# A change to a kernel

A Trainium2 kernel in Tile. Each change is traced through the code before it is run; then its result is given, and at the end why.

## The inputs

From the reference program:

~~~python
D_MODEL = 1024
BATCH = 1
SEQ = 2048
DEPTH = 1
HEAD_DIM = 64
N_ATTN_HEADS = 12
ATTN_WIDTH = N_ATTN_HEADS * HEAD_DIM
N_FOURIER_GROUPS = 4
FOURIER_GROUP_DIM = 64
FOURIER_WIDTH = N_FOURIER_GROUPS * FOURIER_GROUP_DIM
MIX_WIDTH = ATTN_WIDTH + FOURIER_WIDTH
IN_PROJ_WIDTH = 3 * ATTN_WIDTH + FOURIER_WIDTH
DILATED_PATTERNS = ((128, 1), (512, 4), (2048, 16))
N_REL_BUCKETS = 32
REL_MAX_DISTANCE = 1024
D_FF = 2816
CONV_WIDTH = 3
EPS = 1e-6
NEG_INF = -1e30
kernel_name = "hymba_dilated_fnet_convglu_block"
_first_inputs = setup_inputs
_narrow_inputs = setup_inputs
~~~

The reference program's inputs, by name, type and shape:

~~~text
x: float32 [1, 2048, 1024]
norm_mix_gain: float32 [1, 1024]
w_in: float32 [1, 1024, 2560]
attn_out_gain: float32 [1, 768]
rel_bias_table: float32 [32, 12]
fourier_w: float32 [1, 4, 64, 64]
fourier_b: float32 [1, 4, 64]
fourier_out_gain: float32 [1, 256]
w_out: float32 [1, 1024, 1024]
norm_ffn_gain: float32 [1, 1024]
w_gate: float32 [1, 1024, 2816]
w_val: float32 [1, 1024, 2816]
conv_w: float32 [1, 3, 2816]
conv_b: float32 [1, 2816]
w_down: float32 [1, 2816, 1024]
final_norm_gain: float32 [1024]
~~~

## The kernel

This version passes the check below. Parts that the changes do not touch are left out, as marked.

~~~python
import math
from contextlib import ExitStack
import numpy as np
import concourse.bass as bass
import concourse.tile as tile
import concourse.bass_isa as bass_isa
from concourse import mybir
F32 = mybir.dt.float32
F16 = mybir.dt.float16
BF16 = mybir.dt.bfloat16
I32 = mybir.dt.int32
AF = mybir.ActivationFunctionType
OP = mybir.AluOpType
# ... lines 14 to 16 left out
S = 2048
D = 1024
NH = 12
HD = 64
NP = NH // 2
KT = D // 128
AW = NH * HD
FW = 256
DFF = 2816
NF = DFF // 128
EPS = 1e-6
NEG = -1e30
IN_W = 3 * AW + FW
VW = 2 * (HD + 1)
RW = HD + 2
# ... lines 32 to 34 left out
def _shape_constants():
    import jax.numpy as jnp
    nb, max_exact, far = 16, 8, 1024
# ... lines 38 to 40 left out
    for b, (_, d) in enumerate(BRANCHES):
# ... lines 42 to 58 left out
    hi = tw.astype(np.float16)
# ... lines 60 to 74 left out
def sub(ap, off, dims):
    return bass.AP(tensor=ap.tensor, offset=ap.offset + off, ap=dims)
class Block:
    def __init__(self, tc, io, dbg=None, pairs=NP, stop=None):
        self.tc, self.nc, self.io = tc, tc.nc, io
        self.dbg = dbg or {}
        self.pairs = pairs
# ... lines 82 to 95 left out
    def split(self, hi, lo, src, scale):
        nc = self.nc
        nc.scalar.activation(hi, src, AF.Copy, scale=scale)
        nc.vector.scalar_tensor_tensor(lo, src, scale, hi, op0=OP.mult, op1=OP.subtract)
    def split_w(self, hi, lo, src, scale):
        nc = self.nc
        nc.vector.tensor_scalar(src, src, scale, None, op0=OP.mult)
        nc.scalar.activation(hi, src, AF.Copy)
        nc.gpsimd.tensor_tensor(lo, src, hi, op=OP.subtract)
    def rstd(self, ss, dim, name, unit2=None):
# ... lines 106 to 108 left out
        if unit2 is None:
# ... lines 110 to 123 left out
    def rsqrt(self, r, v, name):
# ... lines 125 to 130 left out
        for _ in range(3):
            tt(t, r, r, op=OP.mult)
            tt(t, t, v, op=OP.mult)
            nc.vector.scalar_tensor_tensor(r, t, 1.5, r, op0=OP.add, op1=OP.mult)
    def mm3(self, out, lh, ll, rh, rl, first, last):
        t = self.nc.tensor
        t.matmul(out, lh, rh, start=first, stop=False)
# ... lines 138 to 144 stand in the diff
            ec = ctx.enter_context
            self.const = ec(tc.tile_pool(name="const", bufs=1))
            self.dram = ec(tc.tile_pool(name="dram", bufs=1, space=DRAM))
            with self.pool("smK", 1) as self.small:
                self.consts()
            self.attn_d = self.dram.tile([S, AW], F32, name="attn_d")
            self.four_d = self.dram.tile([S, FW], F32, name="four_d")
            self.x2_d = self.dram.tile([S, D], F32, name="x2_d")
            with ExitStack() as mid:
                ec = mid.enter_context
                self.wst = ec(self.pool("wst", 2))
                with self.pool("smA", 3) as self.small:
                    self.mixer()
                if self.stop in ("attn", "mixer"):
                    nc.sync.dma_start(self.out_ap, self.attn_d[:, :self.pairs * 128] if self.stop == "attn" else self.four_d)
                    self.wp.release()
                    return
                self.small = ec(self.pool("smB", 3))
                self.A0 = ec(self.pool("ga", 1)).tile([128, 7, 2, 4, 128], F16, name="A0")
                self.h2T = ec(self.pool("h2", 1)).tile([128, 2, KT, S], F16, name="h2T")
                self.out_proj()
                if self.stop == "x2":
                    nc.sync.dma_start(self.out_ap, self.x2_d)
# ... lines 168 to 171 left out
    def pool(self, name, bufs, space=None, **kw):
        if space is None:
            return self.tc.tile_pool(name=name, bufs=bufs, reuse_waits="tile", **kw)
        return self.tc.tile_pool(name=name, bufs=bufs, space=space, reuse_waits="tile", **kw)
    def consts(self):
        nc, io, c = self.nc, self.io, self.const
        self.eye = c.tile([128, 128], F32, name="eye")
        nc.sync.dma_start(self.eye, io["c_eye"])
        rp = self.tc.alloc_tile_pool(name="rows", bufs=1, side="right", reuse_waits="tile")
        rows = rp.tile([128, 128], F32, name="rows")
        nc.vector.memset(rows, 0.0)
        for r0, n, key, off in ((R_MIX, 8, "norm_mix_gain", 0), (R_ATT, 6, "attn_out_gain", 0),
                                (R_FOU, 2, "fourier_out_gain", 0), (R_FFN, 8, "norm_ffn_gain", 0),
                                (R_CW, 3 * NF, "conv_w", 0), (R_CB, NF, "conv_b", 0)):
            nc.scalar.dma_start(rows[r0:r0 + n], sub(io[key], off, [[128, n], [1, 128]]))
# ... lines 187 to 191 left out
        rp.release()
        vec = self.vec
        gm = c.tile([128, 4], F32, name="gm")
        for j, (a, b) in enumerate(((R_MIX, R_ATT), (R_ATT, R_FOU), (R_FOU, R_FFN), (R_FFN, R_CW))):
# ... lines 196 to 208 left out
    def load_w(self, src, col, width, row_w, kts, tag, up=13, split_pool=None, name=None):
        nc = self.nc
        st = self.wst.tile([128, kts, width], F32, name="wst_" + tag)
        nc.sync.dma_start(st, sub(src, col, [[row_w, 128], [128 * row_w, kts], [1, width]]))
        am = self.small.tile([128, 1], F32, name="am_" + tag)
        nc.vector.tensor_reduce(am, st.rearrange("p k n -> p (k n)"), axis=AX, op=OP.max, apply_absolute_value=True)
        s, inv = self.pow2(am, up, "w" + tag)
        w = split_pool.tile([128, 2, kts, width], F16, name=name or "w_" + tag)
        self.split_w(w[:, 0], w[:, 1], st, s[:, 0:1])
        return w, inv
    def to_T(self, rows_of, dst, kt0, kts, gcol, mk, n_t0, n_t):
        nc = self.nc
        for k in range(kts):
            t = mk()
            for j in range(n_t):
                nc.tensor.transpose(t[:, j * 128:(j + 1) * 128], rows_of[j][:, k * 128:(k + 1) * 128], self.eye)
            sl = slice(n_t0 * 128, (n_t0 + n_t) * 128)
            self.split(dst[:, 0, kt0 + k, sl], dst[:, 1, kt0 + k, sl], t[:, :n_t * 128],
                       self.gs[:, gcol + k:gcol + k + 1])
# ... lines 228 to 233 stand in the diff
            hT = tc.alloc_tile_pool(name="hT", bufs=1, side="right", reuse_waits="tile")
            self.hT = hT.tile([128, 2, KT, S], F16, name="hT")
            self.qkp = ec(self.pool("qkp", 1))
            with self.pool("pv", 1) as pv, self.pool("fu", 1) as fu, self.pool("psS", 1, PSUM) as self.ps:
                self.mm_bufs, self.fu = 8, fu
                wv = self.load_w(io["w_in"], 2 * AW, 256, IN_W, KT, "v", split_pool=pv)
                with self.pool("xr", 1, side="right") as xr:
                    self.x_chunk(xr, 0)
                    wf, finv = self.load_w(io["w_in"], 3 * AW, FW, IN_W, KT, "v", split_pool=xr, name="wf")
                    self.finv = self.const.tile([128, 1], F32, name="finv")
# ... lines 244 to 249 stand in the diff
                            self.x_chunk(xr, c)
                            self.values(pv, wv, 0, range(2 * c, 2 * c + 2))
# ... lines 252 to 258 stand in the diff
                with self.pool("fg", 1, side="right") as fg:
                    v1 = self.v_units(pv, 1)
                    self.fourier(fg, uT, self.finv, v1)
                    for u in v1:
                        u()
# ... lines 264 to 292 stand in the diff
        nc, io, c = self.nc, self.io, self.const
        if True:
            hot = bv.tile([32, 1152], F32, name="hot")
            nc.scalar.dma_start(hot, io["c_hot"])
            tab = bv.tile([32, NH], F32, name="tab")
            nc.scalar.dma_start(tab, io["rel_bias_table"])
            mk = bv.tile([NH, 1152], F32, name="mk")
            nc.scalar.dma_start(mk, sub(io["c_mask"], 0, [[0, NH], [1, 1152]]))
            out = bv.tile([NH, 1152], F32, name="bvo")
            for j in range(3):
                t = self.mmtile()
                sl = slice(j * 384, (j + 1) * 384)
                nc.tensor.matmul(t[:NH, :384], tab, hot[:, sl], start=True, stop=True)
                nc.vector.tensor_tensor(out[:, sl], t[:NH, :384], mk[:, sl], op=OP.add)
# ... lines 307 to 310 left out
            self.spread_bias(0)
    def spread_bias(self, p):
        if p < self.pairs:
            self.dma(self.bias_d[p], sub(self.bias_1, p * 6 * 384, [[0, 128], [1, 6 * 384]]))
    def x_chunk(self, xr, c):
        nc, io = self.nc, self.io
        rows = []
        for j in range(4):
            r0 = (4 * c + j) * 128
            x = xr.tile([128, D], F32, name="x", bufs=5)
            nc.sync.dma_start(x, sub(io["x"], r0 * D, [[D, 128], [1, D]]))
            sq = xr.tile([128, D], BF16, name="sq", bufs=1)
            ss = self.small.tile([128, 1], F32, name="xss")
            nc.scalar.activation(sq, x, AF.Square, accum_out=ss)
            r = self.rstd(ss, D, "xr")
            nc.vector.tensor_scalar(x, x, r, None, op0=OP.mult)
            rows.append(x)
        self.to_T(rows, self.hT, 0, KT, R_MIX, self.mmtile, 4 * c, 4)
    def v_units(self, pv, j):
        wv = self.load_w(self.io["w_in"], 2 * AW + 256 * j, 256, IN_W, KT, "v", split_pool=pv)
        for t2 in range(S // 256):
            yield lambda t2=t2: self.values(pv, wv, j, range(t2, t2 + 1))
    def values(self, pv, wv, j, t2s):
        nc, io, hT = self.nc, self.io, self.hT
# ... lines 335 to 339 left out
        for t2 in t2s:
            o = self.mmtile()
            for a in range(2):
                tok = slice((2 * t2 + a) * 128, (2 * t2 + a + 1) * 128)
                for k in range(KT):
                    self.mm3(o[:, a * 256:(a + 1) * 256], hT[:, 0, k, tok], hT[:, 1, k, tok],
                             w[:, 0, k], w[:, 1, k], k == 0, k == KT - 1)
            v = pv.tile([128, 2, 4, VW], F16, name="vrow", bufs=2)
            nc.gpsimd.memset(v[:, :, :, HD:HD + 1], 1.0)
            nc.gpsimd.memset(v[:, :, :, VW - 1:VW], 0.0)
            for a in range(2):
                oa = o[:, a * 256:(a + 1) * 256].rearrange("p (h d) -> p h d", d=HD)
                self.split(v[:, a, :, 0:HD], v[:, a, :, HD + 1:VW - 1], oa, 2.0 ** -19)
# ... lines 353 to 370 stand in the diff
        nc.vector.tensor_scalar(t, t, self.ginv[:, 0:1], 2.0 ** 38 / 8, op0=OP.mult, op1=OP.mult)
# ... lines 372 to 461 stand in the diff
                R = at.tile([128, 4, 2, RW], F32, name="R0", bufs=7)
                groups = []
                for g in range(2):
# ... lines 465 to 475 stand in the diff
                groups = []
                for g in range(2):
                    tiles = [(4, rho, 2 * g), (4, rho, 2 * g + 1 if g == 0 else "edge")]
                    groups += [(tiles, h, 2 * g, g == 1 and h == 1) for h in range(2)]
                yield R, groups, lambda R=R, rho=rho: self.rows_dma(R, self.acc_d[1], p * S * 2 * RW, 2 * RW, 4, rho,
                                                                    0, slice(0, 3), 3, out=True)
        else:
            for g in range(4):
                R = at.tile([128, 4, 2, RW], F32, name="R", bufs=3)
                tiles = [(16, 4 * g + j, None) for j in range(4)]
# ... lines 486 to 501 stand in the diff
            st, fin = self.pipe.pop(0)
            if st:
# ... lines 504 to 530 stand in the diff
        w = w or row
        L = S // d
        parts = [(slice(0, 128), full, [[d * row, 128], [128 * d * row, full.stop - full.start], [1, w]],
                  (64 + 128 * m0) * d + r)]
        if edge is not None:
            e = slice(edge, edge + 1)
            parts += [(slice(0, 64), e, [[d * row, 64], [1, w]], r),
                      (slice(64, 128), e, [[d * row, 64], [1, w]], (L - 64) * d + r)]
        for pp, tt, dims, tok in parts:
            v = R[pp, tt]
            v = v.rearrange("p t h r -> p t (h r)") if len(dims) == 3 else v.rearrange("p t h r -> p (t h r)")
            m = sub(dst, base + tok * row, dims)
            if out:
# ... lines 544 to 550 stand in the diff
        nk = L // 128
        hs = slice(h * 64, h * 64 + 64)
        def seq(r, j0, n):
            return slice(r + j0 * d, r + (j0 + n - 1) * d + 1, d)
        plan, o = [], 0
        for (_, r, m) in tiles:
            if m is None:
                plan.append((o, 128, 0, [(slice(0, 128), seq(r, 0, 128), seq(r, 0, 128), [r])]))
                o += 128
            elif m == "edge":
                plan.append((o, 128, 64,
                             [(slice(0, 64), seq(r, 0, 64), seq(r, 0, 128), [r * nk]),
                              (slice(64, 128), seq(r, L - 64, 64), seq(r, L - 128, 128), [r * nk + nk - 1])]))
                o += 128
            else:
                plan.append((o, 256, 0,
                             [(slice(0, 128), seq(r, 64 + 128 * m, 128), seq(r, 128 * m, 256),
# ... lines 568 to 574 stand in the diff
            for (o, wd, _, pieces) in plan:
                for (pp, qs, ks, _) in pieces:
                    nc.tensor.matmul(s_ps[pp, o:o + wd], Tq[:, h, qs], Kd[:, h, ks], start=True, stop=False)
                    nc.tensor.matmul(s_ps[pp, o:o + wd], Tq[hs, h, qs], Kl[hs, ks], start=False, stop=True)
            s_sb = at.tile([128, 512], F32, name="s_sb", bufs=4)
            for j, (o, wd, bc, _) in enumerate(plan):
                nm = R[:, t0 + j, h, RW - 1:RW]
                nc.vector.tensor_tensor_reduce(s_sb[:, o:o + wd], s_ps[:, o:o + wd], bias[:, h, bc:bc + wd],
                                               alpha[:, 1:2], 3.0e38, OP.add, OP.min, nm)
            keep["p"] = s_sb
        def expo():
            s_sb = keep["p"]
            for j, (o, wd, _, _) in enumerate(plan):
                nm = R[:, t0 + j, h, RW - 1:RW]
                nc.scalar.activation(s_sb[:, o:o + wd], s_sb[:, o:o + wd], AF.Exp, scale=-1.0, bias=nm)
        def turn():
            pt = ps.tile([128, 512], F32, name="pt", bufs=2)
            for o in range(0, tot, 128):
                nc.tensor.transpose(pt[:, o:o + 128], keep["p"][:, o:o + 128], self.eye)
            pT = at.tile([128, 2, 512], F16, name="pT", bufs=2)
            nc.scalar.activation(pT[:, 0, :tot], pt[:, :tot], AF.Copy, scale=2.0 ** 14)
            keep["pt"], keep["pT"] = pt, pT
        def rest():
            pt, pT = keep["pt"], keep["pT"]
            nc.vector.scalar_tensor_tensor(pT[:, 1, :tot], pt[:, :tot], 2.0 ** 14, pT[:, 0, :tot],
                                           op0=OP.mult, op1=OP.subtract)
        def sums():
            pT = keep["pT"]
            for j0 in range(0, len(plan), 2):
                av = ps.tile([128, 512], F32, name="av", bufs=2)
                for j in range(2):
                    o, wd, _, pieces = plan[j0 + j]
                    a = j * (HD + 1)
                    for (pp, _, _, blocks) in pieces:
                        for i, n in enumerate(blocks):
                            c = slice(o + i * 128 + pp.start, o + i * 128 + pp.stop)
                            d = av[pp, a:a + HD + 1]
                            self.mm3(d, pT[:, 0, c], pT[:, 1, c], vb[:, n, h, :HD + 1], vb[:, n, h, HD + 1:],
                                     i == 0, i == len(blocks) - 1)
                nc.scalar.activation(R[:, t0 + j0:t0 + j0 + 2, h, :HD + 1],
                                     av[:, :2 * (HD + 1)].rearrange("p (j v) -> p j v", j=2), AF.Copy)
        return scores, expo, turn, rest, sums
    def merge(self, p, q4, Rs, eng):
        nc, at, sm = self.nc, self.at, self.small
        V = [R.rearrange("p t h r -> p (t h) r") for R in Rs]
        nm = [v[:, :, RW - 1] for v in V]
        mn = sm.tile([128, 8], F32, name="mn")
        nc.vector.tensor_tensor(mn, nm[0], nm[1], op=OP.min)
        nc.vector.tensor_tensor(mn, mn, nm[2], op=OP.min)
        e = sm.tile([128, 3, 8], F32, name="mg_e")
        for i in range(3):
            nc.vector.tensor_tensor(e[:, i], mn, nm[i], op=OP.subtract)
        nc.scalar.activation(e, e, AF.Exp)
        el = sm.tile([128, 3, 8], F32, name="mg_l")
        for i in range(3):
            nc.vector.tensor_tensor(el[:, i], e[:, i], V[i][:, :, HD], op=OP.mult)
        nc.vector.tensor_tensor(el[:, 0], el[:, 0], el[:, 1], op=OP.add)
        nc.vector.tensor_tensor(el[:, 0], el[:, 0], el[:, 2], op=OP.add)
        rc = sm.tile([128, 8], F32, name="mg_r")
        nc.vector.reciprocal(rc, el[:, 0])
        nc.vector.tensor_scalar(rc, rc, self.v_inv[p // 2], None, op0=OP.mult)
        nc.vector.tensor_tensor(e, e, rc[:, None, :].to_broadcast([128, 3, 8]), op=OP.mult)
        m = at.tile([128, 8, HD], F32, name="mo", bufs=2)
        for i in range(3):
            dst = m if i == 0 else V[i][:, :, :HD]
# ... lines 640 to 647 stand in the diff
            o = self.mmtile()
            for k in range(KT):
                js = slice(j * 128, (j + 1) * 128)
                self.mm3(o, wf[:, 0, k, js], wf[:, 1, k, js], self.hT[:, 0, k, sl], self.hT[:, 1, k, sl],
                         k == 0, k == KT - 1)
            self.split(uT[j][:, 0, sl], uT[j][:, 1, sl], o, 2.0 ** -19)
    def channel_map(self, xr):
        nc, io, sm = self.nc, self.io, self.small
# ... lines 656 to 659 left out
        for g in range(4):
            q = slice((g % 2) * 64, (g % 2) * 64 + 64)
            nc.sync.dma_start(wb[q, g // 2, q], sub(io["fourier_w"], g * 4096, [[64, 64], [1, 64]]))
        cwf = xr.tile([128, 2, 2, 128], F32, name="cwf")
        for j in range(2):
            o = self.mmtile()
# ... lines 666 to 671 left out
        cw = self.fu.tile([128, 2, 2, 2, 128], F16, name="cw")
# ... lines 673 to 675 left out
    def fourier(self, fp, uT, inv, fill):
        nc, io, sm = self.nc, self.io, self.small
# ... lines 678 to 683 left out
        nc.vector.tensor_scalar(self.kap[:, 1:2], self.kap[:, 1:2], math.sqrt(S * 64.0), None, op0=OP.mult)
        nc.vector.tensor_scalar(kp, kp, 1.0 / math.sqrt(S * 64.0), None, op0=OP.mult)
        nc.vector.tensor_tensor(self.kap[:, 2:3], kp, kp, op=OP.mult)
        G = fp.tile([128, 16, 256], F32, name="G")
        X = [G[:, r] for r in range(9)]
        Y = [None] + [G[:, 8 + r] for r in range(1, 8)]
        def residue(r, n):
            tw = fp.tile([128, 2, 2, 128], F16, name="tw", bufs=2)
            nc.scalar.dma_start(tw, io["c_dft"][:, r])
            o = self.mmtile()
            ov = o.rearrange("p (k j n) -> p k j n", k=2, j=2)
            tok = slice(r, S - 15 + r, 16)
            for j in range(2):
                self.mm3(ov[:, :, j], uT[j][:, 0, tok], uT[j][:, 1, tok], cw[:, 0, j], cw[:, 1, j], True, True)
            z = fp.tile([128, 2, 768], F16, name="z", bufs=2)
            self.split(z[:, 0, 256:], z[:, 1, 256:], o, 2.0 ** -20)
            nc.vector.tensor_scalar(z[:, :, :256], z[:, :, 512:], -1.0, None, op0=OP.mult)
            g = self.mmtile()
            self.mm3(g[:, :n], tw[:, 0, 0], tw[:, 0, 1], z[:, 0, 256:256 + n], z[:, 1, 256:256 + n], True, False)
            self.mm3(g[:, :n], tw[:, 1, 0], tw[:, 1, 1], z[:, 0, :n], z[:, 1, :n], False, True)
            return g
        A, B = OP.add, OP.subtract
        tt = nc.vector.tensor_tensor
        for r in range(8):
            u = next(fill, None)
# ... lines 709 to 721 left out
    def dft16(self, fp, X, Y):
        nc, io = self.nc, self.io
# ... lines 724 to 744 left out
        def put(s1, u, v, op):
            o = fp.tile([128, 256], F32, name="fo", bufs=2)
            tt(o, u, v, op=op)
            nc.sync.dma_start(sub(self.four_d, s1 * 128 * FW, [[FW, 128], [1, FW]]), o)
# ... lines 749 to 756 left out
        put(0, E[0], e, A)
        put(8, E[0], e, B)
# ... lines 759 to 795 left out
    def out_weights(self, fp):
        nc, io, sm = self.nc, self.io, self.small
        self.wo_d = self.dram.tile([128, 2, KT, D], F16, name="wo_d")
        self.wo_c = self.const.tile([128, 2], F32, name="wo_c")
        for n in range(2):
            st, am = [], sm.tile([128, 2], F32, name="am_o")
            for i in range(2):
                t = self.wst.tile([128, KT, 256], F32, name="wst_v")
                nc.sync.dma_start(t, sub(io["w_out"], n * 512 + i * 256, [[D, 128], [128 * D, KT], [1, 256]]))
                nc.vector.tensor_reduce(am[:, i:i + 1], t.rearrange("p k n -> p (k n)"), axis=AX, op=OP.max,
                                        apply_absolute_value=True)
                st.append(t)
# ... lines 808 to 810 left out
            for i in range(2):
                w = fp.tile([128, 2, KT, 256], F16, name="wo_s")
                self.split_w(w[:, 0], w[:, 1], st[i], s[:, 0:1])
                for x in range(2):
                    nc.sync.dma_start(self.wo_d[:, x, :, n * 512 + i * 256:n * 512 + (i + 1) * 256], w[:, x])
    def fourier_out(self):
# ... lines 817 to 823 stand in the diff
            if i == 0:
                stat[g] = sm.tile([128, 8], F32, name="fss")
            t = self.wp.tile([128, AW], F32, name="mrow", bufs=4)[:, :512].rearrange("p (j n) -> p j n", j=2)
            self.dma(t, sub(self.four_d, (8 * g + 2 * i) * 128 * FW, [[FW, 128], [128 * FW, 2], [1, FW]]))
            for j in range(2):
                sq = self.wp.tile([128, AW], F32, name="fo", bufs=2)
                nc.scalar.activation(sq[:, :FW], t[:, j], AF.Square, accum_out=stat[g][:, 2 * i + j:2 * i + j + 1])
                rows[8 * g + 2 * i + j] = t[:, j]
        def norm(g):
# ... lines 833 to 835 left out
            r = sm.tile([128, 8], F32, name="frs")
            self.rsqrt(r, ss, "frs")
            nc.vector.tensor_scalar(r, r, self.kap[:, 0:1], None, op0=OP.mult)
            for i in range(8):
# ... lines 840 to 859 stand in the diff
                nc.gpsimd.tensor_tensor(x, x, e, op=OP.add)
# ... lines 861 to 867 stand in the diff
        for c in range(4):
            if c == 2:
                yield lambda: norm(1)
                self.wo = self.wp.tile([128, 2, 6, D], F16, name="wo")
                self.dma(self.wo, self.wo_d[:, :, :6])
            for k in range(2):
                yield lambda c=c, k=k: turn(c, k)
            for t in range(4 * c, 4 * c + 4):
                for n in range(2):
                    yield lambda t=t, n=n: part(t, n)
            if c == 1:
                for i in range(4):
                    load(1, i)
    def tok_dma(self, t, i, dst, w, out=False):
        parts = [(slice(0, 128), 128 * i - 64)] if i else [(slice(0, 64), 0), (slice(64, 128), S - 64)]
        for pp, r0 in parts:
            d = sub(dst, r0 * w, [[w, pp.stop - pp.start], [1, w]])
            a, b = (d, t[pp]) if out else (t[pp], d)
            self.dma(a, b)
    def load_rows(self, c):
        self.rows[c] = [self.wp.tile([128, AW], F32, name="mrow", bufs=4) for _ in range(4)]
        for j in range(4):
            self.tok_dma(self.rows[c][j], 4 * c + j, self.attn_d, AW)
    def turn_rows(self, c, mk):
        nc, sm, rows = self.nc, self.small, self.rows[c]
        ss = sm.tile([128, 4], F32, name="mss")
        for j in range(4):
            sq = self.wp.tile([128, AW], F32, name="fo", bufs=2)
            nc.scalar.activation(sq, rows[j], AF.Square, accum_out=ss[:, j:j + 1])
        nc.vector.tensor_scalar(ss, ss, 1.0 / AW, EPS, op0=OP.mult, op1=OP.add)
        r = sm.tile([128, 4], F32, name="mrs")
        self.rsqrt(r, ss, "mrs")
        for j in range(4):
            nc.vector.tensor_scalar(rows[j], rows[j], r[:, j:j + 1], None, op0=OP.mult)
        self.mTs[c] = self.wp.tile([128, 2, 6, 512], F16, name="mT", bufs=2)
        self.to_T(rows, self.mTs[c], 0, 6, R_ATT, mk, 0, 4)
    def out_proj(self):
        tc, nc, io, sm = self.tc, self.nc, self.io, self.small
        with ExitStack() as ctx:
# ... lines 907 to 911 left out
            def project(c, j):
                mT = mTs[c]
                x = op.tile([128, D], F32, name="x2", bufs=2)
                self.tok_dma(x, 4 * c + j, self.x2_d, D)
                js = slice(j * 128, (j + 1) * 128)
                for n in range(2):
                    ns = slice(n * 512, (n + 1) * 512)
                    o = ps.tile([128, 512], F32, name="o", bufs=4)
                    for k in range(6):
                        self.mm3(o, mT[:, 0, k, js], mT[:, 1, k, js], w[:, 0, k, ns], w[:, 1, k, ns], k == 0, k == 5)
                    nc.vector.scalar_tensor_tensor(x[:, ns], o, self.wo_c[:, n:n + 1], x[:, ns], op0=OP.mult, op1=OP.add)
                self.tok_dma(x, 4 * c + j, self.x2_d, D, out=True)
                sq = op.tile([128, D], BF16, name="sq", bufs=1)
                ss = sm.tile([128, 1], F32, name="xss")
                nc.scalar.activation(sq, x, AF.Square, accum_out=ss)
                r = self.rstd(ss, D, "xr")
                h = op.tile([128, D], F32, name="h2", bufs=6)
# ... lines 929 to 957 left out
    def glu(self):
        tc, nc, io = self.tc, self.nc, self.io
# ... lines 960 to 965 left out
        with ExitStack() as ctx:
# ... lines 967 to 974 left out
            def prod(n, a, b, first=True, last=True, again=False):
                for k in range(4):
                    for (x, y) in ((0, 0), (0, 1), (1, 0)):
                        for c in range(2):
                            sl = slice(c * 512, (c + 1) * 512)
# ... lines 980 to 1055 left out
        nc, io, sm = self.nc, self.io, self.small
        f = self.wst.tile([128, KT, 256], F32, name="wst_v").rearrange("p (s k) n -> p s (k n)", s=4)
# ... lines 1058 to 1072 left out
            g = self.wst.tile([128, KT, 256], F32, name="wst_v").rearrange("p (s k) n -> p s (k n)", s=4)
# ... lines 1074 to 1081 left out
    def parts(self, dst, src):
        hi, lo = [dst[:, :, x].rearrange("p s k n -> p s (k n)") for x in range(2)]
        self.nc.scalar.activation(hi, src, AF.Copy)
        self.nc.gpsimd.tensor_tensor(lo, src, hi, op=OP.subtract)
# ... lines 1086 to 1090 left out
        nc.scalar.activation(t, gt, AF.Identity, scale=cw[:, 1:2], bias=self.vec[:, R_CB + j:R_CB + j + 1])
# ... lines 1092 to 1100 left out
    def down_scale(self, gp, j):
        nc = self.nc
        st = gp.tile([128, D], F32, name="dws")
        nc.sync.dma_start(st, sub(self.io["w_down"], j * 128 * D, [[D, 128], [1, D]]))
        am = self.small.tile([128, 1], F32, name="am_d")
        nc.vector.tensor_reduce(am, st, axis=AX, op=OP.max, apply_absolute_value=True)
# ... lines 1107 to 1109 left out
    def down(self):
        tc, nc, io, sm = self.tc, self.nc, self.io, self.small
        with ExitStack() as ctx:
# ... lines 1113 to 1120 left out
            _, ap = self.pow2(am, 0, "amx", NF)
# ... lines 1122 to 1129 left out
            for c in range(S // 512):
                sl = slice(c * 512, (c + 1) * 512)
                o = [ps.tile([128, 512], F32, name=f"d{i}") for i in range(8)]
                for k in range(NF):
                    at = dp.tile([128, 512], F32, name="at", bufs=6)
                    nc.sync.dma_start(at, self.a_d[k][:, sl])
                    if c == 0:
                        st = dp.tile([128, D], F32, name="dst", bufs=3)
# ... lines 1138 to 1142 left out
                    for i in range(8):
                        js = slice((i // 2) * 128, (i // 2 + 1) * 128)
                        ns = slice((i % 2) * 512, (i % 2 + 1) * 512)
                        self.mm3(o[i], aT[:, 0, js], aT[:, 1, js], w[k][:, 0, ns], w[k][:, 1, ns], k == 0, k == NF - 1)
                for j in range(4):
# ... lines 1148 to 1150 left out
                    for n in range(2):
                        ns = slice(n * 512, (n + 1) * 512)
# ... lines 1153 to 1161 left out
def kernel(**inputs):
# ... lines 1163 to 1165 left out
    arrays, io = {}, {}
    named = {n: np.ascontiguousarray(inputs[n]) for n in _INS}
    named.update(_shape_constants())
    for n, a in named.items():
        arrays[n] = a
        io[n] = nc.dram_tensor(n, a.shape, mybir.dt.from_np(a.dtype), kind="ExternalInput").ap()
    io["out"] = nc.dram_tensor("out", (1, S, D), F32, kind="ExternalOutput").ap()
# ... lines 1173 to 1175 left out
~~~

## The check

Each version is built for the chip and then run in the instruction-level simulator with its race detector on. The run must end, and the outputs must be finite and agree with the reference within bounds. A version can fail by a data race, a semaphore race, a deadlock, NaN or inf, wrong values, a read of memory that it has not written, or a refusal by the build. The simulator fills memory that was never written with NaN and refuses most reads of bytes that still belong to an earlier tile. Tile gives a tile its slot at its first write; tiles of one tag take their slots in the order in which the code first writes them, while other ready work may be reordered; a deadlock over slots is found when the kernel is built.

## Change 1, to the kernel above

~~~diff
--- before.py
+++ after.py
@@ -138,7 +138,14 @@
         t.matmul(out, lh, rl, start=False, stop=False)
         t.matmul(out, ll, rh, start=False, stop=last)
     def dma(self, dst, src):
-        return self.tc.keep_in_program_order(self.nc.sync.dma_start(dst, src))
+        return self.nc.sync.dma_start(dst, src)
+    def in_order(self, i0):
+        last = {}
+        for i in self.nc.cur_bb.bb.instructions[i0:]:
+            if i.engine in last:
+                self.tc.add_manual_dep(i, last[i.engine].name, mybir.DependencyInfo(
+                    mybir.DependencyClass.NoSync, mybir.DependencyReason.DATA), reason="order")
+            last[i.engine] = i
     def run(self):
         tc, nc, io = self.tc, self.nc, self.io
         with ExitStack() as ctx:
@@ -228,6 +235,7 @@
     def mixer(self):
         tc, nc, io = self.tc, self.nc, self.io
         self.v_d = self.dram.tile([S, NP, 2 * VW], F16, name="v_d")
+        self.qk, self.al, self.G = {}, {}, None
         self.acc_d = [None] + [self.dram.tile([NP, S, 2 * RW], F32, name=f"acc_d{b}") for b in (1, 2)]
         with ExitStack() as ctx:
             ec = ctx.enter_context
@@ -244,6 +252,9 @@
                     nc.vector.tensor_copy(self.finv, finv)
                     uT = [fu.tile([128, 2, S], F16, name=f"uT{j}") for j in range(2)]
                     self.values(pv, wv, 0, range(0, 2))
+                    self.qk_load(0)
+                    self.qk_scale(0)
+                    self.qk_split(0)
                     qk = self.qk_units(0)
                     for c in range(4):
                         if c:
@@ -252,7 +263,7 @@
                         self.fourier_in(wf, uT, c)
                         if c == 2:
                             self.channel_map(xr)
-                        for _ in range(10):
+                        for _ in range(16):
                             next(qk)()
                 with self.pool("bv", 1, side="right") as bv:
                     self.bias_vectors(bv)
@@ -264,29 +275,17 @@
                     self.out_weights(fg)
                     for u in self.v_units(pv, 2):
                         u()
+                    if self.pairs > 1:
+                        self.qk_load(1)
+                        self.qk_scale(1)
+                        self.qk_split(1)
             if self.stop == "mixer":
                 self.wp = hT
                 return
             self.at = ec(self.pool("at", 1))
             self.ps = ec(self.pool("psA", 1, PSUM))
             self.mm_bufs = 2
-            self.todo, self.later, self.ahead = [], [], []
-            self.pipe, self.put = [], None
-            self.vb_next = self.v_blocks(0, 2 if self.pairs == 1 else 0)
-            self.bias = {}
-            for b in range(3):
-                self.load_bias(0, b, self.nxt[3])
-            for p in range(self.pairs):
-                self.cur = self.nxt
-                if p + 1 < self.pairs:
-                    fill = self.qk_units(p + 1)
-                else:
-                    hT.release()
-                    self.wp = tc.alloc_tile_pool(name="wp", bufs=1, side="right", reuse_waits="tile")
-                    fill = self.fourier_out()
-                self.attend(p, fill, p + 1 == self.pairs)
-            for _ in range(3):
-                self.step(None, None)
+            self.attention(hT)
     def mmtile(self):
         return self.ps.tile([128, 512], F32, name="mm", bufs=self.mm_bufs)
     def bias_vectors(self, bv):
@@ -353,18 +352,18 @@
             nc.sync.dma_start(sub(self.v_d, t2 * 256 * NP * 2 * VW + j * 4 * VW,
                                   [[NP * 2 * VW, 128], [128 * NP * 2 * VW, 2], [1, 4 * VW]]),
                               v.rearrange("p a h d -> p a (h d)"))
-    def qk_units(self, p):
-        nc, io, qp, hT = self.nc, self.io, self.qkp, self.hT
+    def qk_load(self, p):
         st = self.wst.tile([128, 2, KT, 128], F32, name="wst_v")
         for i in range(2):
-            self.dma(st[:, i], sub(io["w_in"], i * AW + p * 128,
-                                            [[IN_W, 128], [128 * IN_W, KT], [1, 128]]))
+            self.dma(st[:, i], sub(self.io["w_in"], i * AW + p * 128, [[IN_W, 128], [128 * IN_W, KT], [1, 128]]))
+        self.qk_w = st
+    def qk_scale(self, p):
+        nc, st = self.nc, self.qk_w
         am = self.small.tile([128, 2], F32, name="am_qk")
         nc.vector.tensor_reduce(am, st.rearrange("p i k n -> p i (k n)"), axis=AX, op=OP.max, apply_absolute_value=True)
         s, inv = self.pow2(am, 13, "wqk", 2)
-        w = qp.tile([128, 2, 2, KT, 128], F16, name="wqk")
         for i in range(2):
-            self.split_w(w[:, i, 0], w[:, i, 1], st[:, i], s[:, i:i + 1])
+            nc.vector.tensor_scalar(st[:, i], st[:, i], s[:, i:i + 1], None, op0=OP.mult)
         al = self.small.tile([128, 4], F32, name="alpha")
         t = al[:, 0:1]
         nc.vector.tensor_tensor(t, inv[:, 0:1], inv[:, 1:2], op=OP.mult)
@@ -372,90 +371,139 @@
         nc.vector.tensor_scalar(t, t, self.ginv[:, 0:1], None, op0=OP.mult)
         nc.vector.tensor_scalar(al[:, 1:2], t, -1.0, None, op0=OP.mult)
         nc.vector.tensor_scalar(al[:, 2:3].bitcast(I32), t.bitcast(I32), -1, 254 << 23, op0=OP.mult, op1=OP.add)
+        self.al[p] = al
+    def qk_split(self, p):
+        w = self.qkp.tile([128, 2, 2, KT, 128], F16, name="wqk")
+        for i in range(2):
+            self.nc.scalar.activation(w[:, i, 0], self.qk_w[:, i], AF.Copy)
+            self.nc.gpsimd.tensor_tensor(w[:, i, 1], self.qk_w[:, i], w[:, i, 0], op=OP.subtract)
+        self.wqk = w
+    def qk_units(self, p):
+        nc, qp, hT, w = self.nc, self.qkp, self.hT, self.wqk
         Tq = qp.tile([128, 2, S], F16, name="Tq", bufs=2)
         Kd = qp.tile([128, 2, S], F16, name="Kd", bufs=2)
         Kl = qp.tile([128, S], F16, name="Kl", bufs=2)
-        self.nxt = (Tq, Kd, Kl, al)
-        def part(c, i, q):
+        self.qk[p] = (Tq, Kd, Kl)
+        keep = {}
+        def part(c, i, k):
             sl = slice(c * 512, (c + 1) * 512)
-            if q == 0:
-                self.qk_out = self.mmtile()
-            o = self.qk_out
-            ks = ((0, 1), (2, 3), (4, 5), (6,), (7,))[q]
-            for k in ks:
-                self.mm3(o, w[:, i, 0, k], w[:, i, 1, k], hT[:, 0, k, sl], hT[:, 1, k, sl], k == 0, k == KT - 1)
-            if q < 4:
+            if k == 0:
+                keep["o"] = self.mmtile()
+            o = keep["o"]
+            self.mm3(o, w[:, i, 0, k], w[:, i, 1, k], hT[:, 0, k, sl], hT[:, 1, k, sl], k == 0, k == KT - 1)
+            if k < KT - 1:
                 return
             hi = qp.tile([128, 512], F16, name="qkh", bufs=2)
             lo = qp.tile([128, 512], F16, name="qkl", bufs=2) if i == 0 else Kl[:, sl]
             self.split(hi, lo, o, 2.0 ** -19)
             a, b = slice(0, 64), slice(64, 128)
             dst = Tq if i == 0 else Kd
-            self.dma(dst[a, 0, sl], hi[a])
-            self.dma(dst[b, 1, sl], hi[b])
             src = lo if i == 0 else hi
-            self.dma(dst[b, 0, sl], src[a])
-            self.dma(dst[a, 1, sl], src[b])
+            def put():
+                self.dma(dst[a, 0, sl], hi[a])
+                self.dma(dst[b, 1, sl], hi[b])
+                self.dma(dst[b, 0, sl], src[a])
+                self.dma(dst[a, 1, sl], src[b])
+            self.after(1, put)
         for c in range(S // 512):
             for i in range(2):
-                for q in range(5):
-                    yield lambda c=c, i=i, q=q: part(c, i, q)
-    def load_bias(self, p, b, al):
-        nc = self.nc
+                for k in range(KT):
+                    yield lambda c=c, i=i, k=k: part(c, i, k)
+    def after(self, n, fn):
+        if self.G is None:
+            fn()
+        else:
+            self.timers.setdefault(self.G + n, []).append(fn)
+    def load_bias(self, p, b):
         w, off = (256, 0) if b < 2 else (128, 64)
         t = self.at.tile([128, 2, w], F32, name=f"bias{b}", bufs=1 + b // 2)
         for h in range(2):
             base, pitch = p * 128 * 6 * 384 + (3 * h + b) * 384 + 127 + off, 6 * 384 - 1
             self.dma(t[:, h], sub(self.bias_d, base, [[pitch, 128], [1, w]]))
-        nc.vector.tensor_scalar(t, t, al[:, 2:3], None, op0=OP.mult)
         self.bias[p, b] = t
+    def scale_bias(self, p, b):
+        self.nc.vector.tensor_scalar(self.bias[p, b], self.bias[p, b], self.al[p][:, 2:3], None, op0=OP.mult)
     def v_blocks(self, p, b):
         d = BRANCHES[b][1]
-        v = self.at.tile([128, 16, 2, VW], F16, name="vb", bufs=2)
+        v = self.vb[p, b] = self.at.tile([128, 16, 2, VW], F16, name="vb", bufs=2)
         n = S // d // 128
         row = NP * 2 * VW
         for r in range(d) if n > 1 else [0]:
             dims = [[d * row, 128], [128 * d * row, n] if n > 1 else [row, 16], [1, 2 * VW]]
             cnt = n if n > 1 else 16
             self.dma(v[:, r * n:r * n + cnt].rearrange("p n h d -> p n (h d)"),
-                                   sub(self.v_d, p * 2 * VW + r * row, dims))
-        return v
-    def attend(self, p, fill, last):
-        nc, at = self.nc, self.at
-        self.Tq, self.Kd, self.Kl, self.alpha = self.cur
-        self.spread_bias(p + 1)
-        order = (2, 1, 0) if last else (0, 1, 2)
-        count, self.p = 0, p
-        more = p + 1 < self.pairs
-        for b in order:
-            vb, self.vb_next = self.vb_next, None
-            for R, groups, after in self.batches(p, b, last):
-                for tiles, h, t0, done in groups:
-                    if count in (8, 13, 18, 23) and self.todo:
-                        self.todo.pop(0)()
-                    if count in (12, 17, 22, 27) and self.put:
-                        self.put()
-                        self.put = None
-                    self.step(self.group(h, b, vb, tiles, R, t0), after if done else None)
-                    for _ in range(2 if p + 2 == self.pairs and count % 6 == 5 else 1):
-                        u = next(fill, None)
-                        if u:
-                            u()
-                    count += 1
-                    if (count == 3 and self.todo) or (count == 27 and last):
-                        self.ahead.append(self.others(p if count == 27 else p - 1, 0))
-                    if more and count in (26, 30, 38):
-                        self.load_bias(p + 1, {26: 0, 30: 2, 38: 1}[count], self.nxt[3])
-                    if self.vb_next is None and count % 8 == 5:
-                        nb = order.index(b) + 1
-                        if nb < 3:
-                            self.vb_next = self.v_blocks(p, order[nb])
-                        elif more:
-                            self.vb_next = self.v_blocks(p + 1, 2 if p + 2 == self.pairs else 0)
-        for u in fill:
-            u()
-        self.todo, self.later = self.later, []
-    def batches(self, p, b, last):
+                     sub(self.v_d, p * 2 * VW + r * row, dims))
+    def order(self, p):
+        return (2, 1, 0) if p + 1 == self.pairs else (0, 1, 2)
+    def plan(self, p):
+        at = lambda n, fn: self.timers.setdefault(40 * p + n, []).append(fn)
+        n = p + 1
+        last = n == self.pairs
+        if not last:
+            at(0, lambda: self.spread_bias(n))
+            for b, load, scale in ((0, 18, 32), (2, 22, 33), (1, 34, 46)):
+                at(load, lambda b=b: self.load_bias(n, b))
+                at(scale, lambda b=b: self.scale_bias(n, b))
+        if n + 1 < self.pairs:
+            at(4, lambda: self.qk_load(n + 1))
+            at(14, lambda: self.qk_scale(n + 1))
+            at(35, lambda: self.qk_split(n + 1))
+        g = 0
+        for i, b in enumerate(self.order(p)):
+            nxt = (p, self.order(p)[i + 1]) if i < 2 else (n, self.order(n)[0])
+            if nxt[0] < self.pairs:
+                at(g + 4, lambda nxt=nxt: self.v_blocks(*nxt))
+            g += 8 if b == 2 else 16
+        if p:
+            for q4, load, mix in ((0, 3, 8), (1, 4, 13), (2, 14, 18), (3, 19, 23)):
+                at(load, lambda q4=q4: self.others(p - 1, q4))
+                at(mix, lambda q4=q4: self.mix(p - 1, q4, self.nc.gpsimd, 4))
+        if last:
+            for q4, load, mix, put in ((0, 27, 30, 3), (1, 28, 34, 3), (2, 31, 38, 3), (3, 35, 42, 0)):
+                at(load, lambda q4=q4: self.others(p, q4))
+                at(mix, lambda q4=q4, put=put: self.mix(p, q4, self.nc.gpsimd if put else self.nc.vector, put))
+            at(35, lambda: self.load_rows(0))
+            at(39, lambda: self.turn_rows(0, self.mmtile))
+            at(42, lambda: self.load_rows(1))
+    def attention(self, hT):
+        nc, tc = self.nc, self.tc
+        i0 = len(nc.cur_bb.bb.instructions)
+        self.timers, self.pipe, self.R0, self.Ro, self.bias, self.vb = {}, [], {}, {}, {}, {}
+        self.v_blocks(0, self.order(0)[0])
+        for b in range(3):
+            self.load_bias(0, b)
+            self.scale_bias(0, b)
+        self.G = 0
+        for p in range(self.pairs):
+            self.plan(p)
+            fill = self.qk_units(p + 1) if p + 1 < self.pairs else self.fourier
+            count = 0
+            for b in self.order(p):
+                for R, groups, fin in self.batches(p, b):
+                    for tiles, h, t0, done in groups:
+                        for fn in self.timers.pop(self.G, []):
+                            fn()
+                        n = 2 if p + 1 < self.pairs or count % 8 == 7 else 1
+                        us = [u for u in (next(fill, None) for _ in range(n)) if u] if count else []
+                        self.step(self.group(p, h, b, tiles, R, t0), fin if done else None, us)
+                        self.G += 1
+                        count += 1
+                        if p + 2 == self.pairs and count == 36:
+                            assert next(fill, None) is None
+                            hT.release()
+                            self.wp = tc.alloc_tile_pool(name="wp", bufs=1, side="right", reuse_waits="tile")
+                            self.fourier = self.fourier_out()
+        us = list(self.fourier)
+        for _ in range(4):
+            for fn in self.timers.pop(self.G, []):
+                fn()
+            self.step(None, None, us)
+            us = []
+            self.G += 1
+        assert not self.timers
+        self.G = None
+        self.in_order(i0)
+    def batches(self, p, b):
         at = self.at
         if b == 0:
             for q4 in range(4):
@@ -465,11 +513,8 @@
                     m = 4 * q4 + 2 * g - 1
                     tiles = [(1, 0, m if m >= 0 else "edge"), (1, 0, m + 1)]
                     groups += [(tiles, h, 2 * g, g == 1 and h == 1) for h in range(2)]
-                if last:
-                    after = lambda p=p, q4=q4, R=R: self.mix_last(p, q4, R)
-                else:
-                    after = lambda p=p, q4=q4, R=R: self.later.append(lambda: self.mix(p, q4, R, nc_eng=self.nc.gpsimd))
-                yield R, groups, after
+                self.R0[p, q4] = R
+                yield R, groups, None
         elif b == 1:
             for rho in range(4):
                 R = at.tile([128, 4, 2, RW], F32, name="R", bufs=3)
@@ -486,16 +531,17 @@
                 yield R, [(tiles, h, 0, h == 1) for h in range(2)], lambda R=R, g=g: self.dma(
                     sub(self.acc_d[2], p * S * 2 * RW + 4 * g * 2 * RW, [[16 * 2 * RW, 128], [1, 4 * 2 * RW]]),
                     R.rearrange("p t h r -> p (t h r)"))
-    def step(self, stages, after):
-        self.pipe.append((stages, after))
-        due = lambda back: self.pipe[-1 - back][0] if len(self.pipe) > back else None
-        old = due(2)
+    def step(self, stages, fin, units):
+        self.pipe.append((stages, fin))
+        old = self.pipe[-3][0] if len(self.pipe) > 2 else None
         if old:
             old[2]()
         if stages:
             stages[0]()
         if old:
             old[3]()
+        for u in units[:1]:
+            u()
         if stages:
             stages[1]()
         if len(self.pipe) > 3:
@@ -504,27 +550,22 @@
                 st[4]()
             if fin:
                 fin()
+        for u in units[1:]:
+            u()
     def others(self, p, q4):
-        out = []
+        out = self.Ro[p, q4] = []
         for b in (1, 2):
             o = self.at.tile([128, 4, 2, RW], F32, name=f"Ro{b}", bufs=2)
             self.rows_dma(o, self.acc_d[b], p * S * 2 * RW, 2 * RW, 1, 0, *self.rows0(q4))
             out.append(o)
-        return out
-    def mix_last(self, p, q4, R):
-        self.mix(p, q4, R, nc_eng=self.nc.vector if q4 == 3 else self.nc.gpsimd)
-        self.put()
-        if q4 == 1:
-            self.load_rows(0)
-        elif q4 == 2:
-            self.turn_rows(0, self.mmtile)
-        elif q4 == 3:
-            self.load_rows(1)
-    def mix(self, p, q4, R, nc_eng):
-        Ro = self.ahead.pop(0)
-        if q4 + 1 < 4:
-            self.ahead.append(self.others(p, q4 + 1))
-        self.put = self.merge(p, q4, [R] + Ro, nc_eng)
+    def mix(self, p, q4, eng, put):
+        m = self.merge(p, q4, [self.R0.pop((p, q4))] + self.Ro.pop((p, q4)), eng)
+        store = lambda: self.rows_dma(m.rearrange("p (t h) r -> p t h r", h=2), self.attn_d, p * 128, AW, 1, 0,
+                                      *self.rows0(q4), out=True, w=128)
+        if put:
+            self.after(put, store)
+        else:
+            store()
     def rows0(self, q4):
         return (0, slice(1, 4), 0) if q4 == 0 else (4 * q4 - 1, slice(0, 4), None)
     def rows_dma(self, R, dst, base, row, d, r, m0, full, edge, out=False, w=None):
@@ -544,7 +585,7 @@
                 self.dma(m, v)
             else:
                 self.dma(v, m)
-    def group(self, h, b, vb, tiles, R, t0):
+    def group(self, p, h, b, tiles, R, t0):
         nc, at, ps = self.nc, self.at, self.ps
         d = BRANCHES[b][1]
         L = S // d
@@ -568,7 +609,7 @@
                                [r * nk + m, r * nk + m + 1])]))
                 o += 256
         tot = plan[-1][0] + plan[-1][1]
-        Tq, Kd, Kl, alpha, bias = self.Tq, self.Kd, self.Kl, self.alpha, self.bias[self.p, b]
+        (Tq, Kd, Kl), alpha, bias, vb = self.qk[p], self.al[p], self.bias[p, b], self.vb[p, b]
         keep = {}
         def scores():
             s_ps = ps.tile([128, 512], F32, name="s", bufs=2)
@@ -640,8 +681,7 @@
             eng.tensor_tensor(dst, V[i][:, :, :HD], e[:, i, :, None].to_broadcast([128, 8, HD]), op=OP.mult)
             if i:
                 eng.tensor_tensor(m, m, dst, op=OP.add)
-        return lambda: self.rows_dma(m.rearrange("p (t h) r -> p t h r", h=2), self.attn_d, p * 128, AW, 1, 0,
-                                     *self.rows0(q4), out=True, w=128)
+        return m
     def fourier_in(self, wf, uT, c):
         sl = slice(c * 512, (c + 1) * 512)
         for j in range(2):
@@ -817,7 +857,7 @@
         nc, io, sm = self.nc, self.io, self.small
         w = self.qkp.tile([128, 2, 2, KT, 128], F16, name="wqk").rearrange("p x i k n -> p x i (k n)")
         self.dma(w, self.wo_d[:, :, 6:])
-        mT = [self.qkp.tile([128, 2, S], F16, name=n, bufs=2) for n in ("Tq", "Kd")]
+        mT = []
         self.mTs, self.rows = {}, {}
         rows, stat = {}, {}
         def load(g, i):
@@ -840,20 +880,27 @@
                 t = rows[8 * g + i]
                 nc.vector.tensor_scalar(t, t, r[:, i:i + 1], None, op0=OP.mult)
         def turn(c, k):
+            if not mT:
+                mT.extend(self.qkp.tile([128, 2, S], F16, name=n, bufs=2) for n in ("Tq", "Kd"))
             t = self.mmtile()
             for j in range(4):
                 nc.tensor.transpose(t[:, j * 128:(j + 1) * 128], rows[4 * c + j][:, k * 128:(k + 1) * 128], self.eye)
             sl = slice(c * 512, (c + 1) * 512)
             self.split(mT[k][:, 0, sl], mT[k][:, 1, sl], t, self.gs[:, R_FOU + k:R_FOU + k + 1])
+        xs = {}
+        def x_load(i):
+            xs[i] = self.wst.tile([128, KT, 256], F32, name="wst_v").rearrange("p (j k) n -> p j (k n)", j=2)
+            self.dma(xs[i], sub(io["x"], 2 * i * 128 * D, [[D, 128], [128 * D, 2], [1, D]]))
         def part(t, n):
-            if n == 0 and t % 2 == 0:
-                self.xp = self.wst.tile([128, KT, 256], F32, name="wst_v").rearrange("p (j k) n -> p j (k n)", j=2)
-                self.dma(self.xp, sub(io["x"], t * 128 * D, [[D, 128], [128 * D, 2], [1, D]]))
+            if n == 0 and t == 0:
+                x_load(0)
+            if n == 0 and t % 2 and t < 15:
+                x_load(t // 2 + 1)
             o = self.mmtile()
             ts_, ns = slice(t * 128, (t + 1) * 128), slice(n * 512, (n + 1) * 512)
             for k in range(2):
                 self.mm3(o, mT[k][:, 0, ts_], mT[k][:, 1, ts_], w[:, 0, k, ns], w[:, 1, k, ns], k == 0, k == 1)
-            x = self.xp[:, t % 2, ns]
+            x = xs[t // 2][:, t % 2, ns]
             if n:
                 e = self.wp.tile([128, AW], F32, name="fo", bufs=2)[:, :512]
                 nc.scalar.activation(e, o, AF.Copy, scale=self.wo_c[:, n:n + 1])
@@ -861,7 +908,8 @@
             else:
                 nc.vector.scalar_tensor_tensor(x, o, self.wo_c[:, n:n + 1], x, op0=OP.mult, op1=OP.add)
             if n == 1 and t % 2 == 1:
-                self.dma(sub(self.x2_d, (t - 1) * 128 * D, [[D, 128], [128 * D, 2], [1, D]]), self.xp)
+                self.after(1, lambda: self.dma(sub(self.x2_d, (t - 1) * 128 * D, [[D, 128], [128 * D, 2], [1, D]]),
+                                               xs[t // 2]))
         for i in range(4):
             load(0, i)
         yield lambda: norm(0)
~~~

### Trace

1. The hunks in order.
 - `dma` loses `keep_in_program_order`; `in_order` adds a NoSync edge between consecutive instructions of each engine.
 - `mixer` creates `self.qk`, `self.al` and `G`, splits the weight load into `qk_load`/`qk_scale`/`qk_split` (tags `wst_v`, `am_qk`, `alpha`, `wqk`), runs 16 units per chunk and prepares pair 1 early.
 - The old attend loop becomes `self.attention(hT)`.
 - `qk_units` has 64 units; the `qkh`/`qkl` stores are delayed by `after(1, put)`.
 - `load_bias` and `scale_bias` are separated; `v_blocks` stores into `self.vb`.
 - `plan` sets timers by step number; `attention` runs them.
 - `batches` records `self.R0[p, q4]` and gives branch 0 no `fin`.
 - `step` takes units; `others`, `mix` and `merge` change how the stores are made.
 - `group` takes `p`; `fourier_out` allocates `mT` lazily and prefetches `wst_v` through `x_load`.

2. Step count and pipeline depth. Branch 0 yields 4 x 4 groups = 16, branch 1 yields 4 x 4 = 16 and branch 2 yields 4 x 2 = 8, so a pair has 40 steps, matching `40 * p + n`. In `step`, `self.pipe.append` comes first, then `if len(self.pipe) > 3` pops index 0. Step 0 has length 1, step 2 length 3, and step 3 length 4 pops group 0. So group k runs `scores` and `expo` at step k, `turn` and `rest` at k+2, and `sums` (`st[4]()`) at the end of k+3. Timers for G run before `self.step` of that G.

3. Do the fill units finish in time? With n = 2 and none at count 0, the 64 units end at count 32. `qk_split(n + 1)` at 35 refills the single `wqk` slot after its last matmul. The last `put` is at 33. The assertion at count 36 sees an empty generator. In the last pair counts 1..39 give 39 plus 5 extra (7, 15, 23, 31, 39) = 44 calls; `fourier_out` has 1+10+10+1+10+10 = 42 units, so `list(self.fourier)` is empty and no delayed `x2_d` store is stranded behind an `x_load` in the tail.

4. Could the per-engine order deadlock over slots?
 - `alpha`, 3 slots: al(p+2) is written at 14 of pair p, and al(p-1) was last read at step 39 of pair p-1.
 - `vb`, 2 slots: the next load is at g+4, and the previous branch's last `sums` is at g+2.
 - `bias0` is last read at 15 and reloaded at 18. `bias1` is last read at 31 and reloaded at 34. `bias2` has two slots.
 - `bias1` is scaled at 46, that is step 6 of the next pair, before its first use at 16, or at 8 in the last pair.
 - `R0`, 7 slots: steps 0, 4 and 8 of pair p make 5, 6 and 7 live tiles, while `mix(p-1, 0)` at 8 frees one for step 12.
 - `Ro`, 2 slots: loads 3, 4, 14, 19 against mixes 8, 13, 18, 23 never exceed two.
 - `wst_v`: the `x_load` for i+1 comes three units after the `xs[i-1]` store was scheduled for one step later, so the store is traced first.
 Each slot traced here has its older readers earlier in program order.

5. Are `acc_d` rows stored before `others` reads them? In ordinary pairs branch 2 ends at step 39, and its `fin` runs in step 2 of the next pair; `others(p - 1, 0)` is at 3. In the last pair branch 1 ends at step 23, its `fin` runs in step 26, and `others(p, 0)` is at 27. Both are exactly one step past the store, so these reads are fed.

6. Is each `R0` complete when `mix` reads it? For p-1 the mixes at 8, 13, 18 and 23 of the next pair fall far beyond that pair's step 18, where branch 0's sums end. For the last pair the order is (2, 1, 0), so branch 0 occupies 24..39. Tile q4=0 belongs to groups 24, 25, 26 and 27. By step 2, group 27's `sums` is traced at the end of step 30. The timer is `at(mix, ...)` with mix = 30, and it runs at the start of step 30. So `merge(5, 0, ...)` is traced before the last `sums` of its own tile.

7. What is missing then? Group 27 has t0 = 2 and h = 1. Its only value write is `nc.scalar.activation(R[:, t0 + j0:t0 + j0 + 2, h, :HD + 1], ...)`, giving R[:, 2:4, 1, 0:65]. `scores` wrote only column RW-1. In `merge`, `V[i][:, :, HD]` and then `V[i][:, :, :HD]` read all eight (t, h) rows, including t = 2, 3 with h = 1. No earlier write to that tile covers these columns.
 Could Tile put the sums first? Dependencies follow the traced accesses: the read comes earlier, so the later `sums` becomes a write after a read. `in_order` fixes the same order on each engine. Nothing moves the write ahead.

8. Do the other tiles repeat it? q4=1 owns 28..31, sums end in step 34, mix is 34. q4=2 owns 32..35, sums end in 38, mix is 38. q4=3 owns 36..39, sums end in 42, mix is 42, and the tail's G=242 timer precedes its `step`. All four mixes are one position early. The removed code ran `mix_last` as `fin`, after `st[4]()`, and that ordering is gone.

9. What do the bytes hold? `R0` has 7 slots and twenty tiles were made in pairs 0 to 4, so pair 5's tile sits in a reused slot whose columns 0..64 were filled for an earlier `R0` tile. A read of them through the new tile, before its own write, meets bytes still belonging to the earlier tile, which the simulator refuses. Finite wrong values would follow only if that refusal did not come first.

10. Remaining places. `load_rows(0)` at 35 follows the q4=0 store at 33, and `load_rows(1)` at 42 follows the q4=1 store at 37. `turn_rows` at 39 uses rows already loaded. PSUM in attention is 2 each of `s`, `pt`, `av`, `mm`: eight banks. The new `qk_scale` and `scale_bias` operands are SBUF on VectorE, and `qk_split` on GpSimd reads only SBUF, in keeping with the Trainium skill's PSUM page, which bars GpSimd from PSUM. Lines 907 to 911 and 929 to 957 of `out_proj` are left out and carry no weight here.

11. Weighing. The early merge is certain on every schedule, since the trace order itself places the read before the tile's write. No slot deadlock or build refusal was found ahead of it. The forecast is a stop in the last pair, at `merge` for q4=0, on reading `R[:, 2:4, 1, HD]` that still holds an earlier tile's data.

Verdict before the run: it reads memory that it has not written, or goes out of bounds (chance of passing: 4 in 100).

### Result

The version read memory that it had not written, or went out of bounds.

~~~text
RuntimeError: Attempt to read data for sbuf tensor R0_13512 (id: 1159) accessed memory that's potentially conflicting with
  - R0_8701 (line 510, 
~~~

## Trying a fix

Steps 6 to 9 hold. The refused tile `R0_13512` still overlaps `R0_8701`, whose line 510 is the `R0` allocation; the rest is cut. Each last-pair mix must follow its tile's sums, so 30, 34, 38 and 42 become 31, 35, 39 and 43.

~~~diff
--- before.py
+++ after.py
@@ -460,5 +460,5 @@
                 at(mix, lambda q4=q4: self.mix(p - 1, q4, self.nc.gpsimd, 4))
         if last:
-            for q4, load, mix, put in ((0, 27, 30, 3), (1, 28, 34, 3), (2, 31, 38, 3), (3, 35, 42, 0)):
+            for q4, load, mix, put in ((0, 27, 31, 3), (1, 28, 35, 3), (2, 31, 39, 3), (3, 35, 43, 0)):
                 at(load, lambda q4=q4: self.others(p, q4))
                 at(mix, lambda q4=q4, put=put: self.mix(p, q4, self.nc.gpsimd if put else self.nc.vector, put))
~~~

Sums end in steps 30, 34, 38 and 42, so every merge now follows them. At 31 and 35 the mix is registered before the load that reuses its `Ro` slots. Stores at 34 and 38 still precede `load_rows` at 35 and 42; the third falls at 42, and the tail covers 43. Slot counts stay within bounds. What remains is a fault that the early stop hid, perhaps in left-out lines of `out_proj`. Chance of passing: 88 in 100.

The patched version passed the check.

The run confirms that moving the four last-pair mixes one step later is enough in the simulator; the patched version was not run on a chip. The patch cures the fault: each merge now follows the value sums of its own tile. It keeps the loads and the rest of the change, and gives up one step of earliness in each mix and in the store behind it. The printed code shows no other place to mend.

## Why change 1 failed

The rule is in the code and the message: a tile is read only after its own write, and timers of a step run before `self.step`, while `sums` runs inside `self.step`. A mix set for the very step in which its sums end is therefore too early. In the earlier kernel `mix_last` was the `after`/`fin` callback, run after `st[4]()`.

A chip would be harmed (not run): the order traced makes the merge use stale sums.

The trace in hindsight. The trace's forecast was right, by the real cause. Step 6 decided it, with step 2's k+3 and step 8 for the other three tiles; step 9 foretold the older `R0` tile.

Step 4 is false on `R0`: "make 5, 6 and 7 live tiles". `mix(p-1, 0)` at 8 runs before the first write of that step's tile, so steps 0, 4, 8 and 12 give 5, 6, 6 and 7, within 7 slots. Its "three units" on `wst_v` holds only for odd i: at even i two `turn` units come between, and `norm(1)` once, which makes five or six, so the store is still traced first.

Apart from the two points of step 4 corrected above, the patched version bears out steps 3, 4, 5 and 10 in the simulator, since it keeps those lines apart from the shifted mixes and the stores that follow them. Step 10 rested nothing on the lines left out.

To carry over. When a callback that ran after a group's last pipeline stage becomes a timer with a fixed step number, count the step at which that stage runs and whether timers fire before or after it in the same step.
